# A change to a kernel

A Trainium2 kernel in raw Bass. Each change is traced through the code before it is run; then its result is given, and at the end why.

## The inputs

From the reference program:

~~~python
D_MODEL = 1024
BATCH = 1
SEQ = 256
DEPTH = 1
CHUNK = 64
Q_BLOCK = 128
MEM_LEN = 256
D_MIX = D_MODEL
MLA_HEADS = 8
MLA_NOPE = 64
MLA_ROPE = 32
MLA_V = 64
MLA_WIDTH = MLA_HEADS * MLA_V
Q_LORA = 256
KV_LORA = 128
ROPE_THETA = 10000.0
CONV_CH = D_MIX - MLA_WIDTH
CONV_WIDTH = 31
IN_COLS = Q_LORA + KV_LORA + MLA_ROPE + 2 * CONV_CH
X_HEADS = 4
X_HEAD_DIM = D_MODEL // X_HEADS
N_EXPERTS = 32
TOP_K = 4
D_FF_EXPERT = D_MODEL
SWIGLU_LIMIT = 7.0
SWIGLU_ALPHA = 1.702
MOE_BLOCK = 256
NORM_EPS = 1e-5
MAX_OFFSET = 4096
kernel_name = "hybrid_mla_conformer_memxattn_moe"
_drawn_inputs = setup_inputs
def setup_inputs(seed: int = 0) -> dict:
    key = jax.random.key(seed)
    ks = jax.random.split(key, 32)
    f32 = jnp.float32
    L = DEPTH
    def w(k, shape, fan_in):
        return jax.random.normal(k, shape, f32) * (fan_in ** -0.5)
    def gain(k, shape):
        return 1.0 + 0.02 * jax.random.normal(k, shape, f32)
    def bias(k, shape):
        return 0.01 * jax.random.normal(k, shape, f32)
    x = jax.random.normal(ks[0], (BATCH, SEQ, D_MODEL), f32)
    mem = jax.random.normal(ks[1], (BATCH, MEM_LEN, D_MODEL), f32)
    offs = jax.random.randint(ks[2], (BATCH, 1), 0, MAX_OFFSET, dtype=jnp.int32)
    positions = offs + jnp.arange(SEQ, dtype=jnp.int32)[None, :]
    return {
        "x": x,
        "mem": mem,
        "positions": positions,
        "g_mix": gain(ks[3], (L, D_MODEL)),
        "w_in": w(ks[4], (L, D_MODEL, IN_COLS), D_MODEL),
        "g_q": gain(ks[5], (L, Q_LORA)),
        "w_uq": w(ks[6], (L, Q_LORA, MLA_HEADS * (MLA_NOPE + MLA_ROPE)), Q_LORA),
        "g_kv": gain(ks[7], (L, KV_LORA)),
        "w_ukv": w(ks[8], (L, KV_LORA, MLA_HEADS * (MLA_NOPE + MLA_V)), KV_LORA),
        "w_dw": w(ks[9], (L, CONV_WIDTH, CONV_CH), CONV_WIDTH),
        "b_dw": bias(ks[10], (L, CONV_CH)),
        "g_conv_ln": gain(ks[11], (L, CONV_CH)),
        "b_conv_ln": bias(ks[12], (L, CONV_CH)),
        "w_out": w(ks[13], (L, D_MIX, D_MODEL), D_MIX),
        "g_xattn": gain(ks[14], (L, D_MODEL)),
        "g_mem": gain(ks[15], (L, D_MODEL)),
        "w_xq": w(ks[16], (L, D_MODEL, D_MODEL), D_MODEL),
        "w_xkv": w(ks[17], (L, D_MODEL, 2 * D_MODEL), D_MODEL),
        "w_xo": w(ks[18], (L, D_MODEL, D_MODEL), D_MODEL),
        "g_ffn": gain(ks[19], (L, D_MODEL)),
        "w_router": w(ks[20], (L, D_MODEL, N_EXPERTS), D_MODEL),
        "b_router": bias(ks[21], (L, N_EXPERTS)),
        "w_up": w(ks[22], (L, N_EXPERTS, D_MODEL, 2 * D_FF_EXPERT), D_MODEL),
        "b_up": bias(ks[23], (L, N_EXPERTS, 2 * D_FF_EXPERT)),
        "w_down": w(ks[24], (L, N_EXPERTS, D_FF_EXPERT, D_MODEL), D_FF_EXPERT),
        "b_down": bias(ks[25], (L, N_EXPERTS, D_MODEL)),
        "g_final": gain(ks[26], (D_MODEL,)),
    }
def setup_inputs(seed=0):
    import zlib
    import numpy as np
    out = dict(_drawn_inputs(seed))
    spreads = {}
    factors = {'g_q': 4.188,
     'g_kv': 5.365,
     'b_conv_ln': 20.251,
     'g_xattn': 24.73,
     'b_up': 34.028,
     'b_down': 39.333,
     'g_final': 7.86,
     'b_dw': 8.0,
     'g_conv_ln': 7.451,
     'g_mem': 3.831,
     'g_ffn': 3.937,
     'b_router': 7.729}
    for name, (base, spread) in spreads.items():
        noise = np.random.default_rng([zlib.crc32(name.encode()), seed]).standard_normal(out[name].shape)
        drawn = base * np.exp(spread * noise) if base else spread * noise
        out[name] = __import__('jax').numpy.asarray(drawn.astype(out[name].dtype))
    for name, factor in factors.items():
        out[name] = (out[name] * factor).astype(out[name].dtype)
    return out
~~~

## The kernel

This version passes the check below. Parts that the changes do not touch are left out, as marked.

~~~python
import numpy as np
import concourse.bass as bass
from concourse import mybir
from contextlib import ExitStack
D = 1024
T = 256
M = 256
P = 128
KT = D // P
TT = T // P
CHUNK = 64
HEADS, NOPE, ROPE, VDIM = 8, 64, 32, 64
# ... lines 13 to 19 left out
E, TOPK, FF = 32, 4, 1024
CAP = 64
LIMIT, ALPHA = 7.0, 1.702
EPS = 1e-5
ROPE_THETA = 10000.0
MASKED = -1e30
GROUP = 2
UPS, DOWNS = 8 // GROUP, 4 // GROUP
SLABS = 12
# ... lines 29 to 40 stand in the diff
    jobs += [(f"q{t}{h}", "a", "a") for t in range(2) for h in range(2)]
    jobs += [(f"kn{i}", "a", "a") for i in range(4)]
    jobs += [(f"v{t}", "a", "a") for t in range(2)]
# ... lines 44 to 66 left out
OUTPUT_PARTS = {(t, n): (n * 4, n * 4 + 4) for t in range(2) for n in range(2)}
# ... lines 68 to 70 left out
def build_program(nc, x, mem, positions, g_mix, w_in, g_q, w_uq, g_kv, w_ukv, w_dw, b_dw, g_conv_ln,
# ... lines 72 to 78 left out
    with ctx:
        def sb(name, cols, dt=fp32):
            return ctx.enter_context(nc.sbuf_tensor(name, [P, cols], dt))
        def sem(name):
            return ctx.enter_context(nc.semaphore(name))
        ring = sb("ring", 2 * SLABS * SLAB)
        def slab(i, n=1):
            return ring[:, i * SLAB:(i + n) * SLAB]
# ... lines 87 to 159 left out
        gfin = slab(0)[:, 0:D]
# ... lines 161 to 174 left out
        stat, roots, newton, scrap = small[:, 0:48], small[:, 48:62], small[:, 62:64], small[:, 64:68]
        eps, limits = small[:, 68:69], small[:, 69:69 + T // CAP - 1]
# ... lines 177 to 183 left out
        before = buf_v[:, 512:512 + P]
# ... lines 185 to 187 left out
        PT2 = wr_sb
        G_sb = buf_m[:, 1024:1536]
        P2 = buf_m[:, 1536:1536 + TT * P]
        gslot = buf_m[:, 1792:1793]
# ... lines 192 to 197 left out
        tab4 = table[:, :].rearrange("p (e c) -> p e c", c=4)
        bup4 = bup_sb[:, :].rearrange("p (e h j) -> p e h j", e=E, h=2)
        bcol2 = bcol.rearrange("p (h j) -> p h j", h=2)
# ... lines 201 to 206 stand in the diff
        sig = by_column[:, :, 0, :]
        actT = by_column[:, :, 1, :]
        xg = buf_m[:, 0:512].rearrange("p (k s) -> p k s", k=KT)
        y_sb = buf_m[:, 512:1024]
        low_banks = [ctx.enter_context(nc.psum_tensor(f"bank{i}", [P, BANK], fp32)) for i in range(4)]
        acc2 = [ctx.enter_context(nc.psum_tensor(f"total{t}", [P, D], fp32)) for t in range(TT)]
        banks = [b[:, :] for b in low_banks] + [acc2[t][:, n * BANK:(n + 1) * BANK] for t in range(TT) for n in range(2)]
# ... lines 214 to 218 left out
        for name, first, last in JOBS:
            full_at[name] = (first, 1 + sum(1 for n, f, _ in JOBS[:job_at[name]] if f == first))
            drained_at[name] = (last, 1 + sum(1 for n, _, l in JOBS[:job_at[name]] if l == last))
# ... lines 222 to 248 left out
        def wait_root(eng, name):
            eng.wait_ge(root_ready, 1 + ROOTS.index(name))
# ... lines 251 to 281 left out
        slabs_in = [[sem(f"half{p}_slabs_from_{i * GROUP}_in") for i in range(UPS + DOWNS)] for p in range(2)]
# ... lines 283 to 305 left out
        y_ready = sem("y_scaled_ready")
        total_ready = sem("last_combine_in_total")
        cols_ready = sem("expert_columns_ready")
        passed_ready = sem("passed_ranks_ready")
        bcol_ready = sem("expert_bias_ready")
# ... lines 311 to 318 stand in the diff
        last_biased = sem("last_expert_up_biased")
        last_glu = sem("last_expert_glu_ready")
        last_lin = sem("last_expert_lin_ready")
        last_prod = sem("last_expert_glu_lin_ready")
        last_sig = sem("last_expert_sigmoid_ready")
        last_act = sem("last_expert_act_ready")
        last_down = sem("last_expert_down_full")
        fin_squares = sem("final_squares_summed")
        fin_root = sem("final_root_ready")
        fin_step = sem("final_scale_step")
        fin_scale = sem("final_scale_ready")
        fin_pre = sem("total_with_channel_weights_ready")
        fin_a = sem("output_tile0_ready")
        fin_v = sem("output_tile1_ready")
# ... lines 333 to 336 left out
        down_v = w_down
        def group(p, i):
            return slab(p * SLABS + i * GROUP, GROUP)
        WIDE = GROUP * SLAB
# ... lines 341 to 347 left out
        def _(sp):
            wu_v = w_in[:, 0:KT * TOK_COLS].rearrange("p (k n) -> p k n", k=KT)
            wc_v = w_in[:, KT * TOK_COLS:].rearrange("p (c k n) -> p c k n", c=CT, k=KT)
            def load_pair(i):
                lo, hi = FIRST[i]
                sp.dma_start(wu_sb[:, lo:hi, :], wu_v[:, lo:hi, :]).then_inc(loaded[f"wu{i}"], 16)
# ... lines 354 to 372 left out
            for i in range(2):
                sp.dma_start(wk_sb[:, 4 * i:4 * i + 4, :], w_xkv_v[:, 4 * i:4 * i + 4, 0:D]).then_inc(loaded[f"wk{i}"], 16)
# ... lines 375 to 377 left out
            sp.dma_start(wv_sb, w_xkv_v[:, :, D:2 * D]).then_inc(loaded["wv"], 16)
# ... lines 379 to 387 left out
            def load_up(e, p, i):
                sp.dma_start(group(p, i), up_v[e, :, i * WIDE:(i + 1) * WIDE]).then_inc(slabs_in[p][i], 16)
            def load_down(e, p, i):
                sp.dma_start(group(p, UPS + i), down_v[e, :, i * WIDE:(i + 1) * WIDE]).then_inc(slabs_in[p][UPS + i], 16)
# ... lines 392 to 409 left out
            for h in range(2):
                sp.dma_start(y_sb[h * 64:h * 64 + E, :], b_down[0, :, h * BANK:(h + 1) * BANK]).then_inc(loaded["bdown"], 16)
# ... lines 412 to 414 left out
            load_down(1, 1, 1)
            def last_block(e):
                extra = sp.value_load(meta_i[0:1, bass.ds(e, 1)], min_val=0, max_val=T // CAP - 1)
                first = sp.value_load(meta_i[0:1, bass.ds(e + E, 1)], min_val=0, max_val=E + T * TOPK // CAP)
                return sp.snap(first + extra)
            def load_slab(w, e, p, i, part, half, signal):
                lo = part * WIDE + half * SLAB
                sp.dma_start(slab(p * SLABS + i * GROUP + half), w[e, :, lo:lo + SLAB]).then_inc(signal, 16)
            def load_expert(e, p):
                n2 = last_block(e - 2)
                for i in range(UPS):
                    sp.wait_ge(up_steps, n2 * UPS + (i + 1))
                    if e == E - 2 and i == UPS - 1:
                        load_slab(up_v, e, p, i, i, 0, late_up_in)
                        load_slab(up_v, e, p, i, i, 1, slabs_in[p][i])
                    else:
# ... lines 431 to 437 stand in the diff
            def load_expert_wide(e, p):
                n2 = last_block(e - 2)
                for i in range(2):
                    sp.wait_ge(up_steps, n2 * UPS + 2 * (i + 1))
                    load_four(up_v, e, p, i, i)
                sp.wait_ge(down_steps, n2 * DOWNS + DOWNS)
                load_four(down_v, e, p, 2, 0)
# ... lines 445 to 452 left out
            for i in range(DOWNS):
                sp.wait_ge(up_steps, n2 * UPS + (i + 1))
                load_up(E - 1, 1, i)
            for q in range(2):
                for k in range(2):
                    if q == 0:
                        sp.wait_ge(up_steps, n2 * UPS + (DOWNS + k + 1))
                    load_slab(up_v, E - 1, 1, DOWNS + k, DOWNS + k, q, last_up_in[q][k])
            for q in range(2 * DOWNS):
                if q % 2 == 0:
                    sp.wait_ge(down_steps, n2 * DOWNS + (q // 2 + 1))
                if q < 3:
                    load_slab(down_v, E - 1, 1, UPS + q // 2, q // 2, q % 2, last_down_in[q])
            for f in range(2):
                at = (KT - 2 + f) * D
                sp.dma_start(slab(2 * SLABS - 1)[:, f * D:(f + 1) * D], down_v[E - 1, :, at:at + D]).then_inc(last_down_in[3 + f], 16)
# ... lines 469 to 476 stand in the diff
        def _(pool):
            g = nc.gpsimd
            steps = [0]
# ... lines 480 to 484 left out
            done(g.memset(eps[:, :], EPS))
# ... lines 486 to 489 left out
            for j in range(16):
                done(g.memset(freq[:, j:j + 1], float(np.float32(ROPE_THETA) ** np.float32(-2.0 * j / ROPE))))
# ... lines 492 to 505 left out
            for w in range(TAPS):
                src, wt = z[:, 0, w:w + T], taps[:, w * CT:w * CT + 1]
                prod = conv_prod[:, w % 4, :]
                if w == 0:
                    g.tensor_scalar(acc[:, 0, :], src, wt, vecs[:, 0:1], ALU.mult, ALU.add).then_inc(conv_pool_step, 1)
                else:
# ... lines 512 to 514 left out
                    g.tensor_tensor(acc[:, 0, :], acc[:, 0, :], prod, ALU.add).then_inc(conv_pool_step, 1)
# ... lines 516 to 526 left out
            g.memset(y_sb, 0.0).then_inc(zeroed, 1)
# ... lines 528 to 533 left out
            with pool.Fori(0, E) as e:
                extra = pool.value_load(meta_i[0:1, bass.ds(e, 1)], min_val=0, max_val=T // CAP - 1)
# ... lines 536 to 538 left out
                with pool.Fori(0, pool.snap(extra + 1)) as r:
# ... lines 540 to 544 left out
                    g.tensor_tensor(passed, passed, cap_row, ALU.add).then_inc(passed_ready, 1)
# ... lines 546 to 554 left out
        def _(act):
# ... lines 556 to 561 left out
            def root(dst, src, n):
# ... lines 563 to 572 left out
            for i in range(TT):
                act.wait_ge(loaded[f"x{i}"], 16)
                a.activation(part("qT")[:, i * D:(i + 1) * D], xs[:, i, :], ACT.Square,
                             accum_out=stat[:, i:i + 1]).then_inc(x_squares, 1)
# ... lines 577 to 585 left out
            for i in range(TT):
                if i == 1:
                    wait_drained(act, "u1")
                a.activation(krowsq(i), u_tok[:, i, 0:Q_LORA], ACT.Square,
                             accum_out=stat[:, 4 + i:5 + i]).then_inc(cq_squares, 1)
                a.activation(krowsq(2 + i)[:, 0:KV_LORA], u_tok[:, i, Q_LORA:Q_LORA + KV_LORA], ACT.Square,
                             accum_out=stat[:, 6 + i:7 + i]).then_inc(cq_squares, 1)
# ... lines 593 to 596 left out
            for i in range(TT):
                a.activation(part("KT")[:, i * D:(i + 1) * D], mem_sb[:, i, :], ACT.Square,
                             accum_out=stat[:, 2 + i:3 + i]).then_inc(m_squares, 1)
# ... lines 600 to 676 left out
            for t in range(TT):
                wait_drained(act, f"w{t}1")
                a.activation(slab(13)[:, t * D:(t + 1) * D], xs[:, t, :], ACT.Square,
                             accum_out=stat[:, 8 + t:9 + t]).then_inc(x1_squares, 1)
# ... lines 681 to 706 left out
            a.activation(rows[:, 0].rearrange("p k q -> p (k q)"), xs[:, 0, :], ACT.Square,
                         accum_out=stat[:, 10:11]).then_inc(x2_squares, 1)
            act.wait_ge(x2_squares, 1)
            root(roots[:, 10:11], stat[:, 10:11], D)
            for n, (lo, hi) in enumerate(((0, 6), (6, KT))):
                wait_drained(act, f"wo1{n + 1}")
                a.activation(rows[:, 1, lo:hi].rearrange("p k q -> p (k q)"), xs[:, 1, lo * P:hi * P],
                             ACT.Square, accum_out=stat[:, (14, 11)[n]:(15, 12)[n]]).then_inc(x2_squares, 1)
                if n == 0:
                    act.wait_ge(x2_scale, 1)
                    a.activation(rows[:, 0].rearrange("p k q -> p (k q)"), xs[:, 0, :], ACT.Copy,
                                 scale=stat[:, 10:11]).then_inc(rows_ready, 1)
            act.wait_ge(x2_squares, 3)
            act.wait_ge(half_ready, 1)
            a.activation(roots[:, 11:12], stat[:, 11:12], ACT.Sqrt, bias=stat[:, 15:16], scale=1.0 / D).then_inc(root_ready, 1)
            a.activation(scrap[:, 2:3], eps[:, 0:1], ACT.Exp)
            act.wait_ge(x2_scale, 2)
            a.activation(rows[:, 1].rearrange("p k q -> p (k q)"), xs[:, 1, :], ACT.Copy,
                         scale=stat[:, 11:12]).then_inc(rows_ready, 1)
            act.wait_ge(top_ready, 1)
            a.activation(stat[:, 16:16 + TT * TOPK], stat[:, 16:16 + TT * TOPK], ACT.Exp).then_inc(topexp_ready, 1)
            a.activation(scrap[:, 0:1], eps[:, 0:1], ACT.Copy).then_inc(y_ready, 1)
            wait_drained(act, "meta")
            def gathered(b, bank):
                act.wait_ge(g_full, b + 1)
                a.activation(G_sb, banks[bank], ACT.Copy).then_inc(g_copied, 1)
            act.wait_ge(head_full, 1)
            a.activation(G_sb[:, 0:256], banks[2][:, 0:256], ACT.Copy).then_inc(head_copied, 1)
            act.wait_ge(g_full, 1)
            a.activation(G_sb[:, 256:512], banks[1][:, 0:256], ACT.Copy).then_inc(g_copied, 1)
            wait_full(act, "gT")
            a.activation(PT2[:, :], bank_of("gT")[:, 0:T], ACT.Copy).then_inc(pt_copied, 1)
            with act.Fori(0, E - 1) as e:
                extra = act.value_load(meta_i[0:1, bass.ds(e, 1)], min_val=0, max_val=T // CAP - 1)
                first = act.value_load(meta_i[0:1, bass.ds(e + E, 1)], min_val=0, max_val=E + T * TOPK // CAP)
                with act.Fori(0, act.snap(extra + 1)) as r:
                    b = act.snap(first + r)
                    a.activation(scrap[:, 3:4], eps[:, 0:1], ACT.Sigmoid)
                    act.wait_ge(up_steps, b * UPS + UPS // 2)
                    a.activation(U_sb[:, 0:BANK], banks[0], ACT.Copy).then_inc(u_by_a, 1)
                    act.wait_ge(glu_ready, b * 2 + 1)
                    a.activation(sig[:, 0:4, :], A_sb[:, 0:4, 0, :], ACT.Sigmoid, scale=ALPHA).then_inc(sig_ready, 1)
                    act.wait_ge(glu_ready, b * 2 + 2)
                    a.activation(sig[:, 4:8, :], A_sb[:, 4:8, 0, :], ACT.Sigmoid, scale=ALPHA).then_inc(sig_ready, 1)
                    act.wait_ge(pt_full, b + 2)
                    a.activation(PT2[:, :], banks[0][:, 0:T], ACT.Copy)
                    a.activation(gslot, banks[0][:, T:T + 1], ACT.Copy).then_inc(pt_copied, 1)
                    gathered(b + 1, 1)
                    act.wait_ge(down_steps, b * DOWNS + DOWNS)
                    act.wait_ge(pt_copied, b + 2)
                    a.activation(y_sb, banks[2], ACT.Copy, scale=gslot).then_inc(y_ready, 1)
            extra = act.value_load(meta_i[0:1, E - 1:E], min_val=0, max_val=T // CAP - 1)
            first = act.value_load(meta_i[0:1, 2 * E - 1:2 * E], min_val=0, max_val=E + T * TOPK // CAP)
            with act.Fori(0, act.snap(extra + 1)) as r:
                b = act.snap(first + r)
                def sigmoid(i):
                    js = slice(*PIECES[i])
                    act.wait_ge(last_glu, r * 3 + (i + 1))
                    a.activation(sig[:, js, :], A_sb[:, js, 0, :], ACT.Sigmoid, scale=ALPHA).then_inc(last_sig, 1)
                def copied(i):
                    lo, hi = PIECES[i]
                    act.wait_ge(last_up, r * 3 + (i + 1))
                    a.activation(U_sb[:, lo * P:hi * P], banks[UP_BANKS[i]][:, 0:(hi - lo) * P], ACT.Copy).then_inc(last_u, 1)
                a.activation(scrap[:, 3:4], eps[:, 0:1], ACT.Sigmoid)
# ... lines 771 to 773 left out
                a.activation(PT2[:, :], banks[0][:, 0:T], ACT.Copy)
                a.activation(gslot, banks[0][:, T:T + 1], ACT.Copy).then_inc(pt_copied, 1)
                copied(1)
                sigmoid(1)
# ... lines 778 to 794 stand in the diff
            v = nc.vector
            chain = [0]
            def link(ins):
                chain[0] += 1
                ins.then_inc(v_chain, 1)
                dve.wait_ge(v_chain, chain[0])
            def rstd(name, c, n, tiles=TT, ready=None):
                wait_root(dve, name)
                r, ms, q = roots[:, c:c + tiles], stat[:, c:c + tiles], newton[:, 0:tiles]
                link(v.reciprocal(r, r))
                link(v.tensor_scalar(ms, ms, 1.0 / n, EPS, ALU.mult, ALU.add))
                link(v.tensor_tensor(q, r, r, ALU.mult))
                link(v.tensor_tensor(q, q, ms, ALU.mult))
                link(v.tensor_scalar(q, q, -0.5, 1.5, ALU.mult, ALU.add))
                ins = v.tensor_tensor(ms, r, q, ALU.mult)
                if ready is None:
                    link(ins)
                else:
                    ins.then_inc(ready, 1)
                    dve.wait_ge(ready, 1)
# ... lines 815 to 818 left out
            def gained(i):
                dve.wait_ge(loaded[f"xT{i}"], 16)
                lo, hi = FIRST[i]
                v.tensor_tensor(hT[:, lo:hi, :], xT[:, lo:hi, :], bc(gmix_sb[:, lo:hi], T), ALU.mult).then_inc(h_ready, 1)
            def on_diagonal(dst, c):
                for t in range(TT):
                    v.tensor_scalar(dst[:, t, :], ident[:, :], stat[:, c + t:c + t + 1], None, ALU.mult).then_inc(diag_ready, 1)
# ... lines 826 to 1021 left out
            def residual(t, n):
                job = f"wo{t}{n}"
                lo, hi = OUTPUT_PARTS[t, n]
# ... lines 1025 to 1027 left out
            def columns(t, i):
                job = f"tT{t}{i}"
                lo, hi = OUTPUT_PARTS[t, i]
# ... lines 1031 to 1034 left out
            def token_scale(t, offset):
                ms, q, r = newton[:, 0:1], newton[:, 1:2], roots[:, 10 + t:11 + t]
# ... lines 1037 to 1127 left out
            v.tensor_copy(newton[:, 0:1], eps[:, 0:1]).then_inc(p2b_ready, 1)
            with dve.Fori(0, E - 1) as e:
                extra = dve.value_load(meta_i[0:1, bass.ds(e, 1)], min_val=0, max_val=T // CAP - 1)
                first = dve.value_load(meta_i[0:1, bass.ds(e + E, 1)], min_val=0, max_val=E + T * TOPK // CAP)
                v.tensor_copy(bcol, bup_sb[:, bass.ds(e * (2 * KT), 2 * KT)]).then_inc(bcol_ready, 1)
                with dve.Fori(0, dve.snap(extra + 1)) as r:
# ... lines 1134 to 1136 left out
                    dve.wait_ge(up_steps, b * UPS + UPS)
                    v.tensor_copy(U_sb[:, BANK:2 * BANK], banks[1]).then_inc(u_by_v, 1)
                    dve.wait_ge(bcol_ready, e + 1)
                    for i in range(2):
                        js = slice(4 * i, 4 * i + 4)
                        dve.wait_ge(t_full, b * 2 + (i + 1))
                        bias = bcol2[:, :, js].rearrange("p h j -> p j h").unsqueeze(3).broadcast_to([P, 4, 2, CAP])
                        v.tensor_tensor(A_sb[:, js], banks[2 + i].rearrange("p (j h t) -> p j h t", j=4, h=2),
                                        bias, ALU.add).then_inc(biased, 1)
# ... lines 1146 to 1151 left out
                        v.scalar_tensor_tensor(lin, lin, 1.0, glu, ALU.add, ALU.mult).then_inc(prod_ready, 1)
                        dve.wait_ge(prod_ready, b * 2 + (i + 1))
                        dve.wait_ge(sig_ready, b * 2 + (i + 1))
                        v.tensor_tensor(actT[:, js, :], lin, sig[:, js, :], ALU.mult).then_inc(act_ready, 1)
                    gathered_columns(b + 1, 3)
            extra = dve.value_load(meta_i[0:1, E - 1:E], min_val=0, max_val=T // CAP - 1)
            first = dve.value_load(meta_i[0:1, 2 * E - 1:2 * E], min_val=0, max_val=E + T * TOPK // CAP)
            v.tensor_copy(bcol, bup_sb[:, (E - 1) * 2 * KT:E * 2 * KT]).then_inc(bcol_ready, 1)
            with dve.Fori(0, dve.snap(extra + 1)) as r:
# ... lines 1161 to 1164 left out
                for i, (lo, hi) in enumerate(PIECES):
                    js = slice(lo, hi)
                    dve.wait_ge(last_t, r * 3 + (i + 1))
                    bias = bcol2[:, :, js].rearrange("p h j -> p j h").unsqueeze(3).broadcast_to([P, hi - lo, 2, CAP])
                    full_t = banks[T_BANKS[i]][:, 0:(hi - lo) * P]
                    v.tensor_tensor(A_sb[:, js], full_t.rearrange("p (j h t) -> p j h t", j=hi - lo, h=2),
                                    bias, ALU.add).then_inc(last_biased, 1)
# ... lines 1172 to 1176 left out
                    dve.wait_ge(last_lin, r * 3 + (i + 1))
                    v.scalar_tensor_tensor(lin, lin, 1.0, glu, ALU.add, ALU.mult).then_inc(last_prod, 1)
                    dve.wait_ge(last_prod, r * 3 + (i + 1))
# ... lines 1180 to 1202 stand in the diff
            t_ = nc.tensor
            def begin(job):
                i = job_at[job]
# ... lines 1206 to 1212 left out
            for i in range(WARM):
                t_.matmul(banks[7][:, 0:P], ones[:, :], ones[:, :], start=True, stop=True)
            pe.wait_ge(const_ready, 4)
            ub = [begin(f"u{t}") for t in range(TT)]
            piece_of = [i for i, (lo, hi) in enumerate(FIRST) for k in range(lo, hi)]
# ... lines 1218 to 1240 left out
            def key_job(i):
                b = begin(f"xk{i}")
                for j in range(2):
                    for k in range(KT):
                        pe.wait_ge(loaded[f"wk{k // 4}"], 16)
                        at = (2 * i + j) * P
# ... lines 1247 to 1340 left out
            for k in range(4):
                b = begin(f"oT{k}")
                for h in range(2):
                    at = (2 * k + h) * VDIM
                    t_.matmul(b[h * 64:(h + 1) * 64, 0:T], Vs[:, 0, at:at + VDIM], PT_early[:, 2 * k + h, :],
                              start=True, stop=False)
                for h in range(2):
                    at = (2 * k + h) * VDIM
# ... lines 1349 to 1379 left out
            def residual_transposes(t, i):
                wait_drained(pe, f"w{t}{i}")
                b = begin(f"h2T{t}{i}")
                for k in range(4):
                    at = (4 * i + k) * P
                    ins = t_.transpose(b[:, k * P:(k + 1) * P], xs[:, t, at:at + P], ident[:, :])
                end(f"h2T{t}{i}", ins)
            def query_part(b, i, j, ks):
                wait_drained(pe, f"h2T1{ks[0] // 4}")
                for k in ks:
                    pe.wait_ge(loaded[f"wxq{k // 4}"], 16)
                    at = (2 * i + j) * P
# ... lines 1392 to 1451 left out
            def output_job(t, n, ks=range(KT), b=None):
                lo, hi = OUTPUT_PARTS[t, n]
# ... lines 1454 to 1461 left out
            def columns(t, i):
                wait_drained(pe, f"wo{t}{i}")
                b = begin(f"tT{t}{i}")
                lo, hi = OUTPUT_PARTS[t, i]
# ... lines 1466 to 1508 left out
            def gather_half(half, bank, signal):
                for a in range(TT):
                    for h in range(2):
                        ins = t_.matmul(banks[bank][h * 64:(h + 1) * 64, 0:256], P2v[:, a, h * 64:(h + 1) * 64],
                                        by_half[:, a, h, 2 * half:2 * half + 2, :], start=a == 0, stop=a == 1)
                ins.then_inc(signal, 1)
            def columns_of_half(half, bank, signal):
                for c in range(2):
                    at = (2 * half + c) * P
                    ins = t_.transpose(banks[bank][:, c * P:(c + 1) * P], G_sb[:, at:at + P], ident[:, :])
                ins.then_inc(signal, 1)
            def gather(b, bank):
                pe.wait_ge(p2_ready, b * 2 + 2)
                for a in range(TT):
                    for h in range(2):
                        ins = t_.matmul(banks[bank][h * 64:(h + 1) * 64, :], P2v[:, a, h * 64:(h + 1) * 64],
                                        by_half[:, a, h], start=a == 0, stop=a == 1)
                ins.then_inc(g_full, 1)
            def gather_columns(b, bank):
                pe.wait_ge(g_copied, b + 1)
# ... lines 1529 to 1540 stand in the diff
                first = pe.value_load(meta_i[0:1, bass.ds(e + E, 1)], min_val=0, max_val=E + T * TOPK // CAP)
                return extra, first
            pe.wait_ge(rows_ready, TT)
            pe.wait_ge(p2_ready, 2)
# ... lines 1545 to 1571 left out
            def up_late(p):
                for q in range(2):
                    if q == 0:
                        pe.wait_ge(late_up_in, 16)
                    else:
                        pe.wait_ge(slabs_in[p][UPS - 1], transfers_into(E - 2, UPS - 1) * 16)
# ... lines 1578 to 1580 left out
            def down_block(p, f):
                lo = f % (2 * GROUP) * D
                for h in range(2):
                    ins = t_.matmul(banks[2][h * 64:(h + 1) * 64, :], actT[:, f, :],
                                    group(p, UPS + f // 4)[:, lo + h * BANK:lo + (h + 1) * BANK],
                                    start=f == 0, stop=f == KT - 1)
                return ins
# ... lines 1588 to 1591 left out
            def expert(e, at, turns=0, rounds=None):
                p = at % 2
                extra, first = rounds or rounds_of(e)
                def wait_in(i):
                    if i in starts(at):
                        pe.wait_ge(slabs_in[p][i], transfers_into(at, i) * 16 + turns * 16)
                with pe.Fori(0, pe.snap(extra + 1)) as r:
# ... lines 1599 to 1609 left out
                    pe.wait_ge(y_ready, n + 1)
                    pe.wait_ge(pt_copied, n + 1)
                    combine()
# ... lines 1613 to 1617 left out
                    for a in range(TT):
                        t_.transpose(banks[0][:, a * P:(a + 1) * P], P2bv[a], ident[:, :])
                    for a in range(TT):
                        ins = t_.matmul(banks[0][:, T:T + 1], P2bv[a], gcol[:, a:a + 1], start=a == 0, stop=a == 1)
                    ins.then_inc(pt_full, 1)
                    gather(n + 1, 1)
                    for i in range(DOWNS):
                        if i == 1:
                            pe.wait_ge(pt_copied, n + 2)
# ... lines 1627 to 1634 stand in the diff
                expert(e, e, rounds=(head, None)[e > 0])
            with pe.Fori(WIDE_FROM // 2, WIDE_TO // 2) as turn:
                for p in range(2):
# ... lines 1638 to 1640 left out
            def last_expert(p):
                extra, first = rounds_of(E - 1)
                pe.wait_ge(y_ready, first + 1)
                pe.wait_ge(pt_copied, first + 1)
                combine()
                with pe.Fori(0, pe.snap(extra + 1)) as r:
                    n = pe.snap(first + r)
                    pe.wait_ge(xg_ready, n + 1)
                    def last_columns(i):
                        lo, hi = PIECES[i]
# ... lines 1651 to 1655 left out
                    def last_quarter(q, inputs):
                        pe.wait_ge(last_up_in[q][inputs], 16)
# ... lines 1658 to 1660 left out
                    for i in range(2):
                        pe.wait_ge(slabs_in[p][i], transfers_into(E - 1, i) * 16)
                        for k in range(4 * i, 4 * i + 4):
                            ins = up_products(quarters(p, i), UP_BANKS[0], 0, BANK, k, k == 0, k == KT - 1)
# ... lines 1665 to 1668 left out
                    for a in range(TT):
                        t_.transpose(banks[0][:, a * P:(a + 1) * P], P2bv[a], ident[:, :])
                    for a in range(TT):
                        ins = t_.matmul(banks[0][:, T:T + 1], P2bv[a], gcol[:, a:a + 1], start=a == 0, stop=a == 1)
                    ins.then_inc(pt_full, 1)
                    last_quarter(0, 1).then_inc(last_up, 1)
                    pe.wait_ge(last_biased, r * 3 + 1)
                    last_quarter(1, 0)
                    pe.wait_ge(pt_copied, n + 2)
# ... lines 1678 to 1699 stand in the diff
        'w_up', 'b_up', 'w_down', 'b_down', 'g_final', 'x_t', 'mem_t', 'by_channel']
def kernel(**inputs):
    import concourse.bacc as bacc
# ... lines 1703 to 1705 left out
    inputs = {n: np.asarray(v) for n, v in inputs.items()}
    def by_partition(v):
        return v.reshape(-1, P).T
    for n in ("x", "mem"):
        inputs[f"{n}_t"] = inputs[n][0].reshape(T, KT, P).transpose(2, 1, 0).reshape(P, KT * T)
    inputs["by_channel"] = np.concatenate(
        [by_partition(inputs["w_dw"][0])] + [by_partition(inputs[n][0]) for n in (
            "b_dw", "g_conv_ln", "b_conv_ln", "g_q", "g_kv", "g_mix", "g_mem", "g_xattn", "g_ffn")], axis=1)
    w = inputs["w_in"][0].reshape(KT, P, IN_COLS).transpose(1, 0, 2)
    conv = w[:, :, TOK_COLS:].reshape(P, KT, 2, CT, P).transpose(0, 3, 1, 2, 4)
# ... lines 1716 to 1721 stand in the diff
        arrays[f"in_{name}_dram"] = a
        args.append(nc.dram_tensor(f"in_{name}_dram", a.shape, mybir.dt.from_np(a.dtype), kind="ExternalInput").ap())
    args.append(nc.dram_tensor("out_dram", (1, T, D), mybir.dt.float32, kind="ExternalOutput").ap())
# ... lines 1725 to 1727 left out
~~~

## The check

Each version is built for the chip and then run in the instruction-level simulator with its race detector on. The run must end, and the outputs must be finite and agree with the reference within bounds. A version can fail by a data race, a semaphore race, a deadlock, NaN or inf, wrong values, a read of memory that it has not written, or a refusal by the build. The simulator fills memory that was never written with NaN and refuses most reads of bytes that still belong to an earlier tile.

## Change 1, to the kernel above

~~~diff
--- before.py
+++ after.py
@@ -29,12 +29,14 @@
 WIDE_FROM, WIDE_TO = 4, 28
 PIECES = [(0, 4), (4, 6), (6, 8)]
 UP_BANKS, T_BANKS = [0, 1, 3], [3, 0, 1]
+LAST_DOWN = [(0, 0), (0, 4), (1, 0), (1, 4), (1, 6)]
 ABSENT = 4096.0
 SLAB = 2 * D
 WARM = 10
 FIRST = [(0, 1), (1, 2), (2, 4), (4, 6), (6, 8)]
 NVEC = 15 + 4 * KT
 BANK = 512
+PART = 256
 def trunk_jobs():
     jobs = [("u0", "a", "a"), ("rx", "v", "v"), ("u1", "v", "v"), ("cv0", "a", "v")]
     jobs += [("cqT", "v", "v"), ("ckvT", "v", "v"), ("krT", "a", "a"), ("rm", "v", "v"), ("cv1", "a", "v")]
@@ -201,6 +203,15 @@
         P2v = P2.rearrange("p (a s) -> p a s", a=TT)
         P2bv = [mean_w[:, 0:P], channel_vecs[:, 0:P]]
         out_sb = slab(2).rearrange("p (a n) -> p a n", a=TT)
+        squared = slab(4).rearrange("p (i n) -> p i n", i=4)
+        sums, half_mean, half_less = stat[:, 12:16], stat[:, 24:26], stat[:, 26:28]
+        mean_less, fin_rstd = stat[:, 28:30], stat[:, 30:32]
+        def out_part(t, h):
+            return out_sb[:, t, h * BANK:(h + 1) * BANK]
+        def gain_part(h):
+            return gfin[:, h * BANK:(h + 1) * BANK]
+        def total_part(t, h):
+            return acc2[t][:, h * BANK:(h + 1) * BANK]
         U_sb = buf_f[:, 0:1024]
         A_sb = buf_f[:, 1024:2048].rearrange("p (j h t) -> p j h t", j=KT, h=2)
         by_column = U_sb.rearrange("p (j s t) -> p j s t", j=KT, s=2)
@@ -311,8 +322,10 @@
         cap_set = sem("pool_constants_set")
         zeroed = sem("first_combine_zeroed")
         last_up_in = [[sem(f"last_up_quarter{2 + q}_inputs{k}_in") for k in range(2)] for q in range(2)]
-        last_down_in = [sem(f"last_down_rows_from_{f}_in") for f in (0, 2, 4, 6, 7)]
+        last_down_in = [sem(f"last_down_part{h}_rows_from_{f}_in") for h, f in LAST_DOWN]
         late_up_in = sem("third_up_quarter_of_last_but_one_in")
+        late_down_in = [sem(f"down_rows_from_{4 * i}_of_last_but_one_in") for i in range(DOWNS)]
+        last_y = sem("last_expert_y_part_scaled")
         last_up = sem("last_expert_up_piece_full")
         last_u = sem("last_expert_up_piece_drained")
         last_t = sem("last_expert_up_transposed")
@@ -431,7 +444,11 @@
                         load_up(e, p, i)
                 for i in range(DOWNS):
                     sp.wait_ge(down_steps, n2 * DOWNS + (i + 1))
-                    load_down(e, p, i)
+                    if e == E - 2:
+                        load_slab(down_v, e, p, UPS + i, i, 0, late_down_in[i])
+                        load_slab(down_v, e, p, UPS + i, i, 1, slabs_in[p][UPS + i])
+                    else:
+                        load_down(e, p, i)
             def load_four(w, e, p, i, part):
                 lo = part * 2 * WIDE
                 sp.dma_start(slab(p * SLABS + i * 4, 4), w[e, :, lo:lo + 2 * WIDE]).then_inc(slabs_in[p][2 * i], 16)
@@ -469,8 +486,9 @@
             sp.wait_ge(up_steps, n1 * UPS + 1)
             sp.dma_start(gfin, g_final.rearrange("(a n) -> a n", a=1).broadcast_to([P, D])).then_inc(loaded["late"], 16)
             extra = sp.value_load(meta_i[0:1, E - 1:E], min_val=0, max_val=T // CAP - 1)
-            for a, ready in ((0, fin_a), (1, fin_v)):
-                sp.wait_ge(ready, extra + 1)
+            for a in range(TT):
+                sp.wait_ge(fin_a, extra * TT + (a + 1))
+                sp.wait_ge(fin_v, extra * TT + (a + 1))
                 sp.dma_start(out[0, a * P:(a + 1) * P, :], out_sb[:, a, :]).then_inc(stored, 16)
             sp.wait_ge(stored, 16 * TT)
         @block.gpsimd
@@ -778,17 +796,29 @@
                 copied(2)
                 sigmoid(2)
                 a.activation(scrap[:, 1:2], eps[:, 0:1], ACT.Sqrt)
-                act.wait_ge(last_down, r + 1)
                 act.wait_ge(pt_copied, b + 2)
-                a.activation(y_sb, banks[2], ACT.Copy, scale=gslot).then_inc(y_ready, 1)
+                def scaled_part(h):
+                    act.wait_ge(last_down, r * 2 + (h + 1))
+                    a.activation(y_sb[:, h * PART:(h + 1) * PART], banks[2 + h][:, 0:PART], ACT.Copy,
+                                 scale=gslot).then_inc(last_y, 1)
+                def squares(t, h):
+                    act.wait_ge(total_ready, r * 4 + (2 * h + t + 1))
+                    a.activation(squared[:, 2 * h + t], total_part(t, h), ACT.Square,
+                                 accum_out=sums[:, 2 * h + t:2 * h + t + 1]).then_inc(fin_squares, 1)
+                scaled_part(0)
+                squares(0, 0)
+                squares(1, 0)
+                scaled_part(1)
+                act.wait_ge(fin_step, r * 8 + 2)
                 for t in range(TT):
-                    act.wait_ge(total_ready, r * 2 + (t + 1))
-                    a.activation(out_sb[:, t, :], acc2[t][:, :], ACT.Square,
-                                 accum_out=stat[:, 12 + t:13 + t]).then_inc(fin_squares, 1)
-                act.wait_ge(fin_squares, r * 2 + 2)
-                a.activation(roots[:, 12:14], stat[:, 12:14], ACT.Sqrt, bias=eps[:, 0:1], scale=1.0 / D).then_inc(fin_root, 1)
-                act.wait_ge(fin_scale, r + 1)
-                a.activation(out_sb[:, 0, :], out_sb[:, 0, :], ACT.Copy, scale=stat[:, 12:13]).then_inc(fin_a, 1)
+                    squares(t, 1)
+                    act.wait_ge(fin_squares, r * 4 + (t + 3))
+                    a.activation(roots[:, 12 + t:13 + t], sums[:, 2 + t:3 + t], ACT.Sqrt, bias=half_mean[:, t:t + 1],
+                                 scale=1.0 / D).then_inc(fin_root, 1)
+                for t in range(TT):
+                    act.wait_ge(fin_pre, r * 2 + (t + 1))
+                    act.wait_ge(fin_scale, r * 2 + (t + 1))
+                    a.activation(out_part(t, 0), out_part(t, 0), ACT.Copy, scale=fin_rstd[:, t:t + 1]).then_inc(fin_a, 1)
                 gathered(b + 1, 1)
         @block.vector
         def _(dve):
@@ -1180,23 +1210,26 @@
                     dve.wait_ge(last_sig, r * 3 + (i + 1))
                     v.tensor_tensor(actT[:, js, :], lin, sig[:, js, :], ALU.mult).then_inc(last_act, 1)
                 dve.wait_ge(loaded["late"], 16)
-                dve.wait_ge(fin_squares, r * 2 + 1)
-                v.tensor_tensor(out_sb[:, 0, :], acc2[0][:, :], gfin, ALU.mult).then_inc(fin_pre, 1)
-                rt2, ms, q = roots[:, 12:14], stat[:, 12:14], newton[:, 0:2]
-                dve.wait_ge(fin_root, r + 1)
-                v.reciprocal(rt2, rt2).then_inc(fin_step, 1)
-                v.tensor_scalar(ms, ms, 1.0 / D, EPS, ALU.mult, ALU.add).then_inc(fin_step, 1)
-                dve.wait_ge(fin_step, r * 5 + 1)
-                v.tensor_tensor(q, rt2, rt2, ALU.mult).then_inc(fin_step, 1)
-                dve.wait_ge(fin_step, r * 5 + 3)
-                v.tensor_tensor(q, q, ms, ALU.mult).then_inc(fin_step, 1)
-                dve.wait_ge(fin_step, r * 5 + 4)
-                v.tensor_scalar(q, q, -0.5, 1.5, ALU.mult, ALU.add).then_inc(fin_step, 1)
-                dve.wait_ge(fin_step, r * 5 + 5)
-                v.tensor_tensor(ms, rt2, q, ALU.mult).then_inc(fin_scale, 1)
-                dve.wait_ge(fin_scale, r + 1)
-                v.scalar_tensor_tensor(out_sb[:, 1, :], acc2[1][:, :], stat[:, 13:14], gfin, ALU.mult,
-                                       ALU.mult).then_inc(fin_v, 1)
+                for t in range(TT):
+                    dve.wait_ge(fin_squares, r * 4 + (t + 1))
+                    v.tensor_tensor(out_part(t, 0), total_part(t, 0), gain_part(0), ALU.mult).then_inc(fin_pre, 1)
+                v.tensor_scalar(half_mean, sums[:, 0:2], 1.0 / D, EPS, ALU.mult, ALU.add).then_inc(fin_step, 1)
+                v.tensor_scalar(half_less, sums[:, 0:2], -0.5 / D, -0.5 * EPS, ALU.mult, ALU.add).then_inc(fin_step, 1)
+                dve.wait_ge(fin_step, r * 8 + 2)
+                for t in range(TT):
+                    root, less, q = roots[:, 12 + t:13 + t], mean_less[:, t:t + 1], newton[:, t:t + 1]
+                    dve.wait_ge(fin_squares, r * 4 + (t + 3))
+                    v.scalar_tensor_tensor(less, sums[:, 2 + t:3 + t], -0.5 / D, half_less[:, t:t + 1], ALU.mult,
+                                           ALU.add).then_inc(fin_step, 1)
+                    dve.wait_ge(fin_root, r * 2 + (t + 1))
+                    v.reciprocal(root, root).then_inc(fin_step, 1)
+                    dve.wait_ge(fin_step, r * 8 + (3 * t + 4))
+                    v.scalar_tensor_tensor(q, root, root, less, ALU.mult, ALU.mult).then_inc(fin_step, 1)
+                    dve.wait_ge(fin_step, r * 8 + (3 * t + 5))
+                    v.scalar_tensor_tensor(fin_rstd[:, t:t + 1], q, 1.5, root, ALU.add, ALU.mult).then_inc(fin_scale, 1)
+                    dve.wait_ge(fin_scale, r * 2 + (t + 1))
+                    v.scalar_tensor_tensor(out_part(t, 1), total_part(t, 1), fin_rstd[:, t:t + 1], gain_part(1), ALU.mult,
+                                           ALU.mult).then_inc(fin_v, 1)
                 gathered_columns(b + 1, 0)
         @block.tensor
         def _(pe):
@@ -1529,12 +1562,18 @@
                 for c in range(4):
                     ins = t_.transpose(banks[bank][:, c * P:(c + 1) * P], G_sb[:, c * P:(c + 1) * P], ident[:, :])
                 ins.then_inc(x_full, 1)
-            def combine(last=False):
+            def combine():
                 for a in range(TT):
                     for h in range(2):
-                        ins = t_.matmul(banks[4 + 2 * a + h], PT2[h * 64:(h + 1) * 64, a * P:(a + 1) * P],
-                                        y_sb[h * 64:(h + 1) * 64, :], start=False, stop=last)
-                    if last:
+                        t_.matmul(banks[4 + 2 * a + h], PT2[h * 64:(h + 1) * 64, a * P:(a + 1) * P],
+                                  y_sb[h * 64:(h + 1) * 64, :], start=False, stop=False)
+            def combine_part(part):
+                lo = part * PART
+                for a, h in ((0, 0), (1, 1), (0, 1), (1, 0)):
+                    ins = t_.matmul(banks[4 + 2 * a + part][:, h * PART:(h + 1) * PART],
+                                    PT2[h * 64:(h + 1) * 64, a * P:(a + 1) * P],
+                                    y_sb[h * 64:(h + 1) * 64, lo:lo + PART], start=False, stop=a != h)
+                    if a != h:
                         ins.then_inc(total_ready, 1)
             def rounds_of(e):
                 extra = pe.value_load(meta_i[0:1, bass.ds(e, 1)], min_val=0, max_val=T // CAP - 1)
@@ -1627,8 +1666,13 @@
                             pe.wait_ge(biased, n * 2 + 2)
                             gather_columns(n + 1, 3)
                         pe.wait_ge(act_ready, n * 2 + (i + 1))
-                        wait_in(UPS + i)
+                        if at == E - 2:
+                            pe.wait_ge(late_down_in[i], 16)
+                        else:
+                            wait_in(UPS + i)
                         for f in range(4 * i, 4 * i + 4):
+                            if at == E - 2 and f % 4 == 2:
+                                wait_in(UPS + i)
                             ins = down_block(p, f)
                         ins.then_inc(down_steps, 1)
             for e in range(WIDE_FROM):
@@ -1678,22 +1722,32 @@
                     last_columns(1)
                     last_quarter(1, 1).then_inc(last_up, 1)
                     last_columns(2)
-                    landed = {0: 0, 2: 1, 4: 2, 6: 3, 7: 4}
                     acted = {0: 1, 4: 2, 6: 3}
-                    for f in range(KT):
-                        if f in acted:
-                            pe.wait_ge(last_act, r * 3 + acted[f])
-                        if f in landed:
-                            pe.wait_ge(last_down_in[landed[f]], 16)
-                        ins = down_block(p, f)
-                    ins.then_inc(last_down, 1)
-                    pe.wait_ge(y_ready, n + 2)
+                    rows_of_last = slab(p * SLABS + 2 * UPS, 4)
+                    def last_down_rows(part, fs):
+                        for f in fs:
+                            if part == 0 and f in acted:
+                                pe.wait_ge(last_act, r * 3 + acted[f])
+                            if (part, f) in LAST_DOWN:
+                                pe.wait_ge(last_down_in[LAST_DOWN.index((part, f))], 16)
+                            for h in range(2):
+                                at = (part * KT + f) * BANK + h * PART
+                                ins = t_.matmul(banks[2 + part][h * 64:(h + 1) * 64, 0:PART], actT[:, f, :],
+                                                rows_of_last[:, at:at + PART], start=f == 0, stop=f == KT - 1)
+                        return ins
+                    last_down_rows(0, range(KT)).then_inc(last_down, 1)
+                    last_down_rows(1, range(4))
+                    pe.wait_ge(last_y, r * 2 + 1)
                     pe.wait_ge(pt_copied, n + 2)
-                    combine(last=True)
+                    combine_part(0)
+                    last_down_rows(1, range(4, KT)).then_inc(last_down, 1)
+                    pe.wait_ge(last_y, r * 2 + 2)
+                    pe.wait_ge(fin_pre, r * 2 + 2)
+                    combine_part(1)
                     gather(n + 1, 1)
                     gather_columns(n + 1, 0)
-                    pe.wait_ge(fin_a, r + 1)
-                    pe.wait_ge(fin_v, r + 1)
+                    pe.wait_ge(fin_a, r * TT + TT)
+                    pe.wait_ge(fin_v, r * TT + TT)
             last_expert(1)
 _INS = ['x', 'mem', 'positions', 'g_mix', 'w_in', 'g_q', 'w_uq', 'g_kv', 'w_ukv', 'w_dw', 'b_dw', 'g_conv_ln',
         'b_conv_ln', 'w_out', 'g_xattn', 'g_mem', 'w_xq', 'w_xkv', 'w_xo', 'g_ffn', 'w_router', 'b_router',
@@ -1716,6 +1770,8 @@
     inputs["w_in"] = np.concatenate([w[:, :, :TOK_COLS].reshape(P, -1), conv.reshape(P, -1)], axis=1)
     inputs["w_up"] = np.asarray(inputs["w_up"])[0].reshape(E, 2, 4, P, 2, 2, 2, 256).transpose(0, 3, 5, 1, 6, 2, 4, 7).reshape(E, P, KT * 2 * FF)
     inputs["w_down"] = np.asarray(inputs["w_down"])[0].reshape(E, KT, P, D).transpose(0, 2, 1, 3).reshape(E, P, KT * D)
+    inputs["w_down"] = np.concatenate([inputs["w_down"][:E - 1], inputs["w_down"][E - 1:].reshape(1, P, KT, 2, 2, PART).transpose(
+        0, 1, 3, 2, 4, 5).reshape(1, P, KT * D)])
     inputs["b_up"] = np.asarray(inputs["b_up"])[0].reshape(E, 2, KT, P).transpose(3, 0, 1, 2).reshape(P, E * 2 * KT)
     for name in _INS:
         a = np.ascontiguousarray(inputs[name])
~~~

### Trace

1. Hunks in order.
- Constants `LAST_DOWN` (five part/row pairs) and `PART = 256`.
- Views: `squared` = slab(4) as [P,4,512]; `sums` stat 12:16, `half_mean` 24:26, `half_less` 26:28, `mean_less` 28:30, `fin_rstd` 30:32; 512-column halves of `out_sb`, `gfin`, `acc2`.
- Semaphores: `last_down_in` renamed (five as before); new `late_down_in[2]`, `last_y`.
- SP: expert 30's down groups load slab by slab; the stores wait `fin_a` and `fin_v` at `extra*2+(a+1)`.
- ACT, last expert: `y_sb` in two column parts from banks 2 and 3 (signal `last_y`, no `y_ready`), four squares, a root per tile.
- DVE, last expert: `fin_pre` twice, eight `fin_step`, `fin_scale` and `fin_v` twice.
- PE: `combine` loses `last`; new `combine_part`; split waits for expert 30; `last_down_rows` into banks 2 and 3.
- Host: last expert's `w_down` reordered.

2. Host layout against loads. The reshape (1,P,KT,2,2,PART) transposed (0,1,3,2,4,5) gives index part*4096 + f*512 + h*256 + c, which equals `at = (part*KT+f)*BANK + h*PART`. The original column is part*512 + h*256 + c. `rows_of_last` = slabs 20..23. The loads q=0,1,2 fill slabs 20, 21, 22 with columns 0, 2048, 4096 onward: (0,0), (0,4), (1,0). The two D-wide loads cover 6144..7167 and 7168..8191: (1,4) and (1,6). All five match `LAST_DOWN`.

3. Values of `combine_part`. Bank 2+part, partitions h*64.., holds output columns part*512+h*256. The destination `banks[4+2a+part][:, h*256..]` is tile a, the same columns. Do the two 64-row halves of `PT2` hold the same slots? The old `combine` already multiplies half h of `PT2` with half h of `y_sb` for column half h, and the new one pairs them likewise. All matmuls have `start=False`; earlier `combine` calls wrote whole banks without clearing, so the sums accumulate. The Trainium skill, PSUM — Partial Sum Buffer, gives `last_mm` no effect, so `stop=a != h` changes no value.

4. Row tiles in `combine_part`. Order (a,h): (0,0) bank 4+part rows 0..63; (1,1) bank 6+part rows 64..127; (0,1) bank 4+part rows 64..127; (1,0) bank 6+part rows 0..63. That page warns that two row tiles writing one bank × quadrant at once collide. The first and third matmul are such a pair, with no semaphore between them. The third uses the row tile of the second, and matmuls start and end in program order. Whether this holds the pair apart the Trainium skill does not say; a possible bank conflict remains.

5. Counts per round r. `total_ready` rises at (0,1) and (1,0): part 0 gives 1, 2, part 1 gives 3, 4; `squares(t,h)` waits 2h+t+1. `fin_step`: 2 + 3·2 = 8. For t=0, `less` 3, reciprocal 4, q 5; waits 4 and 5. For t=1: 6, 7, 8; waits 7 and 8. `last_down`, `last_y`, `fin_pre`, `fin_root`, `fin_scale`, `fin_a`, `fin_v` each rise twice. Each has one incrementing engine.

6. Deadlock chain. PE part 0 → `last_down` 1 → `scaled_part(0)` → `last_y` 1 → `combine_part(0)` → squares 1, 2 → DVE `fin_pre` 1, 2, `fin_step` 2. PE finishes part 1 → `scaled_part(1)` → `combine_part(1)` → squares 3, 4 → roots → `fin_scale` → `fin_a`, `fin_v`. No cycle. The dropped `y_ready` increment: the only wait left in `last_expert` is `first + 1`, met by the earlier experts and the priming increment.

7. PSUM engine pairs. Bank 4: ACT square done (`fin_squares` 1) before DVE reads; bank 6 likewise at 2. Banks 5, 7: DVE reads after `fin_squares` t+3. PE writes bank 5 after `fin_pre` r*2+2. Round r+1 writes follow `pe.wait_ge(fin_a…)` and `fin_v`. Bank 3 is new for the down product. Its earlier users include the DVE bias read of piece 0 (`T_BANKS[0]`), the piece 2 up product and `copied(2)`. PE's `last_act` waits at r*3+1 and r*3+3 come behind those through `last_sig` and the DVE chain, in part 0, before part 1 starts. ACT reading bank 2 runs beside PE writing bank 3: different banks.

8. First tile's DVE inputs. `half_mean` and `half_less` read `sums[:, 0:2]` after `fin_squares` r*4+2. ACT overwrites `sums[2:4]` only after `fin_step` r*8+2, and reads `half_mean` under the same wait. `half_less` is read after the DVE's own wait at r*8+2. The in-place reciprocal waits `fin_root`. Arithmetic: less = −0.5·(mean+eps), q = root²·less, rstd = (q+1.5)·root, the same Newton step as before. A `scalar_tensor_tensor` with pointer scalar `root` and inputs all at partition 0 has the form already used for `fin_v`'s product, one PSUM input at most.

9. Overlaps in `stat`. `sums` now covers 14 and 15, last used for the x2 half sums before routing. Columns 16..23 hold the top-k exponentials and stay untouched. Whether 24..31 hold live routing data is in lines left out.

10. `squared` on slab 4. Slab 4 is up group 2 of p=0, loaded for expert 30 and read by PE in its rounds. ACT writes after `total_ready`, set by a later matmul; matmuls complete in order. The four squares write disjoint 512 columns. Across rounds, the same slice is rewritten after `total_ready` r*4+…, which follows PE's wait on `fin_a`, itself behind `fin_scale` and `fin_squares`. Ordered.

11. `out_sb` halves. `out_part(t,0)`: DVE writes (`fin_pre`), ACT scales in place (`fin_a`); `out_part(t,1)`: DVE only. A next-round DVE write waits `fin_squares`, behind PE's `fin_a` wait. Stores wait both counts of the final round: extra=0 gives 1 and 2.

12. `y_sb`. `scaled_part(0)` follows `last_down`, issued after the opening `combine()`. `scaled_part(1)` writes columns 256..511; `combine_part(0)` reads 0..255. Disjoint bytes.

13. Expert 30. With `WIDE_TO = 28`, expert 30 appears to go through `load_expert`. Half 0 signals `late_down_in[i]` once, half 1 signals `slabs_in`, one transfer per group as before. `down_block` rows f%4 of 0,1 lie in slab 0, rows 2,3 in slab 1, where `wait_in` now stands. `gfin` on slab 0 keeps its wait. The body of `starts` is left out; the increment count it relies on is unchanged.

14. Weighing. Layout, counts and cross-engine orders close. No certain fault is found. The riskiest new access is the same-bank pair from different row tiles in step 4, possible only; next is PE's write to bank 3, closed by `pe.wait_ge(last_act, r * 3 + acted[f])`. The forecast is a pass, with a bank conflict as the likeliest failure otherwise.

Verdict before the run: it passes the check (chance of passing: 66 in 100).

### Result

The version failed with a data race.

~~~text
PsumBankConflict: PSUM bank conflict (core 0): PE WRITE(total0) and the earlier PE WRITE(total0) both use PSUM bank 4, partitions 0-31, and nothing orders them: the earlier instruction is PE instruction #2947 and engine PE is only synchronized with PE instructions through #2938. PSUM collision: two Tensor Engine matmuls from different row tiles (stationary operands at SBUF partitions 0 and 64, tiling mode 64x128) write the same PSUM bank quadrant (partitions 0-127 and 0-127) without ordering. The PE array runs different row tiles of one tiling mode concurrently; on trn2 this is NRT error 1004 (PSUM_COLLISION) at 4 or more fp32 columns per matmul and silently wrong sums at 1-2 columns.
Prior Instruction I-4487 :  PE Matmult wait:S[transposed_onehot_copied]>=R[PE_tmp_4429] out=[dt.float32@total0_set:[[1024, 128], [1, 256]]] in=[dt.float32@buf_m_set+512:[[2048, 64], [1, 256]], dt.float32@wr_sb_set:[[256, 64], [1, 128]]] start_tensor_calc=False stop_tensor_calc=False tile_size=(64, 128) tile_position=(0, 0) 
Current Instruction I-4489 :  PE Matmult out=[dt.float32@total0_set+256:[[1024, 128], [1, 256]]] in=[dt.float32@buf_m_set+131584:[[2048, 64], [1, 256]], dt.float32@wr_sb_set+16384:[[256, 64], [1, 128]]] start_tensor_calc=False stop_tensor_calc=True tile_size=(64, 128) tile_position=(64, 0)  update:S[last_combine_in_total]++1
~~~

## Trying a fix

Step 4 found it: I-4487 (#2947, tile_position (0, 0)) and I-4489 ((64, 0)) are `combine_part`'s first and third matmuls on `total0`, bank 4. Queue order is insufficient. A completion wait between the pairs is needed; counting all four matmuls in `total_ready` supplies it without another semaphore.

~~~diff
--- before.py
+++ after.py
@@ -803,5 +803,5 @@
                                  scale=gslot).then_inc(last_y, 1)
                 def squares(t, h):
-                    act.wait_ge(total_ready, r * 4 + (2 * h + t + 1))
+                    act.wait_ge(total_ready, r * 8 + (4 * h + t + 3))
                     a.activation(squared[:, 2 * h + t], total_part(t, h), ACT.Square,
                                  accum_out=sums[:, 2 * h + t:2 * h + t + 1]).then_inc(fin_squares, 1)
@@ -1568,12 +1568,13 @@
                         t_.matmul(banks[4 + 2 * a + h], PT2[h * 64:(h + 1) * 64, a * P:(a + 1) * P],
                                   y_sb[h * 64:(h + 1) * 64, :], start=False, stop=False)
-            def combine_part(part):
+            def combine_part(part, r):
                 lo = part * PART
                 for a, h in ((0, 0), (1, 1), (0, 1), (1, 0)):
+                    if (a, h) == (0, 1):
+                        pe.wait_ge(total_ready, r * 8 + (4 * part + 2))
                     ins = t_.matmul(banks[4 + 2 * a + part][:, h * PART:(h + 1) * PART],
                                     PT2[h * 64:(h + 1) * 64, a * P:(a + 1) * P],
                                     y_sb[h * 64:(h + 1) * 64, lo:lo + PART], start=False, stop=a != h)
-                    if a != h:
-                        ins.then_inc(total_ready, 1)
+                    ins.then_inc(total_ready, 1)
             def rounds_of(e):
                 extra = pe.value_load(meta_i[0:1, bass.ds(e, 1)], min_val=0, max_val=T // CAP - 1)
@@ -1740,9 +1741,9 @@
                     pe.wait_ge(last_y, r * 2 + 1)
                     pe.wait_ge(pt_copied, n + 2)
-                    combine_part(0)
+                    combine_part(0, r)
                     last_down_rows(1, range(4, KT)).then_inc(last_down, 1)
                     pe.wait_ge(last_y, r * 2 + 2)
                     pe.wait_ge(fin_pre, r * 2 + 2)
-                    combine_part(1)
+                    combine_part(1, r)
                     gather(n + 1, 1)
                     gather_columns(n + 1, 0)
~~~

The wait at 2, and at 6 for part 1, puts the completed first pair before both opposite row tiles, closing banks 4 to 7. ACT now waits at 3, 4, 7 and 8, the second pair's increments; rounds advance by 8. Later uncounted increments follow the counted ones. A count slip would race or deadlock, but the printed counts close. The remaining risk is a hidden fault in the `stat` columns or the split loads, so a pass is likely. Chance of passing: 80 in 100.

The patched version passed the check.

The pass confirms that the completion wait removes the reported conflict; the patched version was not run on a chip. The patch cures the fault for both pairs of each part. One wait covers both opposite row tiles, so the overlap between the first and the second pair is given up. The separate increment on (0,0) is not needed, since (1,1) completes after it. No other printed place shows the slip.

## Why change 1 failed

The rule is in the Trainium skill, PSUM — Partial Sum Buffer: different row tiles must not write one bank at the same time, and software must synchronise them. Before the change `combine` wrote `banks[4 + 2 * a + h]` with row tile `h`, so within one call each bank saw a single row tile.

The skill page and the message both give error 1004 on trn2 when such writes overlap at 4 or more columns, and these have 256; whether they overlap in this sequence on a chip was not tested.

The trace in hindsight. Step 4 named the pair, "The first and third matmul are such a pair, with no semaphore between them", then left it open with "Whether this holds the pair apart the Trainium skill does not say". The PSUM page that it cited leaves this synchronisation to software, and the Trainium skill, TensorE: Matmul & The Clock Gate, shows row tiles starting about 4 ns apart and running concurrently. In-order start and end does not mean that one matmul ends before a later one starts, and the matmul in between is no separator. The step did not carry the finding over to the second pair, (1,1) and (1,0).

Step 3 holds on values, but did not remark that `h`, the bank index in the old `combine`, now selects columns within one bank. Step 14's "No certain fault is found" is false: it ranked the conflict "possible only", though the failing version's `combine_part` contains no `pe.wait_ge`. The patched version has one.

To carry over. When a change alters the PSUM destination of row-tiled matmuls, list bank and row tile for each matmul in order. Between writes of two different row tiles of one tiling mode to one bank × quadrant, PE needs a wait on a semaphore that shows the first has completed, directly or through another engine, or an explicit drain; program order or an interleaved matmul is no substitute.
